# A change to a kernel

A Trainium2 kernel in raw Bass. Each change is traced through the code before it is run; then its result is given, and at the end why.

## The inputs

From the reference program:

~~~python
D_MODEL = 1024
BATCH = 1
SEQ = 512
DEPTH = 2
GRID_W = 64
CTX_LEN = 256
N_MIXERS = 2
RMS_EPS = 1e-6
RW_HEAD = 64
RW_WIDTH = D_MODEL
RW_HEADS = RW_WIDTH // RW_HEAD
W_LORA = 64
A_LORA = 64
RW_IN_COLS = 4 * RW_WIDTH + 2 * (W_LORA + A_LORA)
RW_MIX_COLS = 3 * RW_WIDTH + 2 * (W_LORA + A_LORA)
GN_EPS = 64e-5
DA_HEADS = 8
DA_HEAD = 64
DA_VHEAD = 2 * DA_HEAD
DA_QW = DA_HEADS * 2 * DA_HEAD
DA_VW = DA_HEADS * DA_VHEAD
DA_GW = DA_VW
DA_IN_COLS = 2 * DA_QW + DA_VW + DA_GW
SUBLN_EPS = 1e-5
ROPE_THETA = 10000.0
ROPE_FREQS = DA_HEAD // 4
Q_BLOCK = 128
N_A = (DEPTH + 1) // 2
N_B = DEPTH // 2
EPS = 1e-6
N_MOD = 9
GROUP_W = 256
MIX_W = 4 * GROUP_W
FNET_HEADS = 4
FNET_HD = GROUP_W // FNET_HEADS
MLA_HEADS = 4
QK_NOPE = 64
QK_ROPE = 32
AXIS_ROPE = QK_ROPE // 2
V_HD = 64
Q_RANK = 192
KV_RANK = 128
ROPE_BASE = 10000.0
SGU_HEADS = 4
SGU_HD = GROUP_W // SGU_HEADS
SGU_CHUNK = 128
POOL_WINDOWS = (2, 4, 8, 16)
POOL_GROUPS = len(POOL_WINDOWS)
D_FF = 2816
OFF_F = 0
def setup_inputs(seed=0):
    out = dict(first_inputs(seed))
    for name, value in second_inputs(seed + 1).items():
        if name != "x":
            out[name + "_2"] = value
    return out
def setup_inputs(seed=0):
    import zlib
    import numpy as np
    out = dict(_drawn_inputs(seed))
    spreads = {}
    factors = {'norm_g': 6.042,
     'rw_w2': 44.588,
     'rw_a0': 7.036,
     'rw_a2': 7.198,
     'rw_gn_g': 64.0,
     'rw_gn_b': 64.0,
     'da_qn': 42.377,
     'da_kn': 49.826,
     'da_lam': 8.0,
     'da_subln': 177.336,
     'ctx_2': 64.0,
     'c_ctx_2': 20.191,
     'g_ffn1_2': 21.368,
     'g_q_2': 200.0,
     'w_uq_2': 10.314,
     'g_kv_2': 200.0,
     'g_sgu_2': 29.208,
     'b_sgu_2': 200.0,
     's_pool_2': 22.52,
     'g_ffn2_2': 22.216,
     'rw_kk': 6.877,
     'b_ada_2': 8.0,
     'w13_ffn1_2': 4.157,
     'w2_ffn1_2': 4.194,
     'g_mix_2': 6.58,
     'w_in_2': 2.972,
     'w_fnet_2': 23.799,
     'w_ukv_2': 3.398,
     'w_sgu_2': 8.0,
     'w_pool_2': 8.0,
     'w_out_2': 2.939,
     'w13_ffn2_2': 4.161,
     'w2_ffn2_2': 4.17}
    for name, (base, spread) in spreads.items():
        noise = np.random.default_rng([zlib.crc32(name.encode()), seed]).standard_normal(out[name].shape)
        drawn = base * np.exp(spread * noise) if base else spread * noise
        out[name] = jnp.asarray(drawn.astype(out[name].dtype))
    for name, factor in factors.items():
        out[name] = (out[name] * factor).astype(out[name].dtype)
    return out
~~~

## The kernel

This version passes the check below. Parts that the changes do not touch are left out, as marked.

~~~python
import math
from contextlib import ExitStack
import concourse.bass as bass
import numpy as np
from concourse import mybir
from concourse.alu_op_type import AluOpType as ALU
F32 = mybir.dt.float32
F32R = mybir.dt.float32r
ACT = mybir.ActivationFunctionType
AX = mybir.AxisListType.X
P = 128
D = 1024
KT = D // P
LAT = 512
CTX = 256
T = LAT + CTX
# ... lines 17 to 19 left out
HD = 64
# ... lines 21 to 24 left out
DEPTH = 2
# ... lines 26 to 89 left out
    for name, L in (("dft_lat", LAT), ("dft_ctx", CTX)):
# ... lines 91 to 93 left out
        both = np.stack([np.cos(a) * s, -np.sin(a) * s], 0).reshape(2, L // P, P, L)
# ... lines 95 to 97 left out
        for c0, L in BOTH:
# ... lines 99 to 104 left out
    out, at = {}, 0
# ... lines 106 to 121 left out
SIGNALS = (
# ... lines 123 to 126 left out
    "gate_silu_ready", "gate_squares_ready", "gelu_ready", "hat_done", "hat_ready", "head_done", "heads_copied",
    "heads_done", "k_norm_ready", "k_normed", "k_projected", "k_ready", "k_rstd_broadcast", "k_rstd_ready",
    "k_square_ready", "k_sum_done", "k_taken", "kv_copied", "kv_squares_ready", "lam_broadcast", "lam_exps",
# ... lines 130 to 132 left out
    "norm_gain_ready", "norm_out_ready", "norm_rstd_broadcast", "norm_rstd_ready", "norm_std_ready", "norm_sum_done",
    "normed_ready", "o_centred", "o_copied", "o_done", "o_ready", "o_rstd_broadcast", "o_rstd_ready", "o_scaled",
# ... lines 135 to 137 left out
    "q_heads_ready", "q_heads_rotated", "q_projected", "q_squares_ready", "q_taken", "qk_normed", "qk_roped",
# ... lines 139 to 144 left out
SHARED = {
# ... lines 146 to 160 left out
    "qk_rstd_ready": "norm_gain_ready",
# ... lines 162 to 166 left out
    "tile_done1": "normed_ready",
# ... lines 168 to 196 left out
    "da_x_lo_odd": "bonus_ready",
    "x_sums_made": "streams_ready",
    "x_sums_hi": "state_ready",
    "x_sums_lo": "scan_done",
# ... lines 201 to 206 stand in the diff
        self.h = stack.enter_context(nc.semaphore(name))
        self.name, self.base, self.per = name, 1, 1
    def at(self, i, k):
        return self.per * i + (self.base + k)
# ... lines 211 to 213 left out
    def mark(self, ins, sig=None):
        sig = sig or self.own
# ... lines 216 to 218 left out
    def __call__(self, ins, sig=None):
        sig = self.mark(ins, sig)
        self.eng.wait_ge(sig.h, sig.at(self.i, self.count[sig]))
    def end(self, before={}):
        for sig, n in self.count.items():
            n -= before.get(sig, 0)
            assert n == sig.per, f"{sig.name}: {n} a turn, stated {sig.per}"
class RowNorm:
    def __init__(self, K, C, at, buf):
        self.K, self.C, self.at, self.buf = K, C, at, [b[:, 0:C] for b in buf]
        sig = K.sig
        self.sq_ready, self.acc_ready, self.sum_done = sig("squares_ready"), sig("squares_added"), sig("norm_sum_done")
        self.std_ready, self.rec_ready, self.rstd_done = sig("norm_std_ready"), sig("norm_rstd_ready"), sig("norm_rstd_broadcast")
        self.std, self.rec = K.small[:, 0:C // P], K.small[:, 8:8 + C // P]
    def square(self, act, k):
        if k > 2:
            act.wait_ge(self.acc_ready.h, self.acc_ready.at(0, k - 2))
        self.K.nc.scalar.activation(self.buf[k and 1 + k % 2], self.K.x3(self.K.X)[:, k, 0:self.C], ACT.Square).then_inc(self.sq_ready.h, 1)
    def add(self, dve, L, k):
        dve.wait_ge(self.sq_ready.h, self.sq_ready.at(0, k + 1))
        L(self.K.nc.vector.tensor_tensor(self.buf[0], self.buf[0], self.buf[1 + k % 2], ALU.add), self.acc_ready)
    def add_first(self, pool):
        for k in range(1, KT - 2):
            pool.wait_ge(self.sq_ready.h, self.sq_ready.at(0, k + 1))
# ... lines 243 to 245 left out
    def add_last(self, dve, k):
        dve.wait_ge(self.acc_ready.h, self.acc_ready.at(0, k - 1))
        dve.wait_ge(self.sq_ready.h, self.sq_ready.at(0, k + 1))
        self.K.nc.vector.tensor_tensor(self.buf[0], self.buf[0], self.buf[1 + k % 2], ALU.add).then_inc(self.acc_ready.h, 1)
    def root(self, act):
        act.wait_ge(self.sum_done.h, self.sum_done.at(0, 1))
        self.K.nc.scalar.activation(self.std, self.K.PS[:, self.at:self.at + self.C // P], ACT.Sqrt, bias=self.K.const("eps")[:, 0:1],
                                    scale=1.0 / D).then_inc(self.std_ready.h, 1)
    def reciprocal(self, dve, L):
        dve.wait_ge(self.std_ready.h, self.std_ready.at(0, 1))
        L.mark(self.K.nc.vector.reciprocal(self.rec, self.std), self.rec_ready)
    def spread(self, pe, free, b, n):
        pe.wait_ge(*free)
        self.K.keep_awake(b, n)
        pe.wait_ge(self.acc_ready.h, self.acc_ready.at(0, KT - 1))
        mm, PS, at = self.K.nc.tensor.matmul, self.K.PS, self.at
        for t in range(self.C // P):
            ins = mm(PS[:, at + t:at + t + 1], self.buf[0][:, t * P:t * P + P], self.K.const("ones")[:, 0:1], start=True, stop=True)
        ins.then_inc(self.sum_done.h, 1)
        self.K.keep_awake(b, 1)
        pe.wait_ge(self.rec_ready.h, self.rec_ready.at(0, 1))
        for t in range(self.C // P):
            ins = mm(PS[:, at + t * P:at + t * P + P], self.rec[:, t:t + 1].broadcast_to([P, P]), self.K.const("ident"), start=True, stop=True)
        ins.then_inc(self.rstd_done.h, 1)
    def end(self):
        self.K.advance(KT, self.sq_ready)
        self.K.advance(KT - 1, self.acc_ready)
        self.K.advance(1, self.sum_done, self.std_ready, self.rec_ready, self.rstd_done)
class Kernel:
    def __init__(self, nc, stack, dram):
# ... lines 276 to 281 left out
        self.phase_at, _ = offsets(phase_tables())
# ... lines 283 to 285 left out
        self.mods = self.sb(stack, "mods", 192 * 2)
        self.small = self.sb(stack, "small", 512)
        self.PS = stack.enter_context(nc.psum_tensor("banks", [P, 8 * PSUM_BANK], F32))
# ... lines 289 to 300 left out
    def mixer_buffers(self, scope, tag, wkv=False):
        self.arena_n = 24448 + T
        self.mixer_at = (self.nc.sbuf_base + 31) // 32 * 32
        self.HN = self.sb(scope, f"x_normed_{tag}", KT * T)
# ... lines 305 to 308 left out
    def overlay(self, tag, sizes):
        return [self.nc.alloc_sbuf_tensor_at(f"{name}_{tag}", [P, n], F32R, offset=self.mixer_at + 4 * at)[:, :] for name, n, at in sizes]
    def prefetch(self, sp, n, src):
        sp.dma_start(self.land[n], src).then_inc(self.sig(f"w_ready{n}", 16).h, 16)
    def keep_awake(self, b, n):
        for _ in range(n):
            self.nc.tensor.matmul(self.PS[:, b * 512:b * 512 + 256], self.const("ident"), self.consts[:, 0:256], start=True, stop=True)
    def sig(self, name, per=1):
        s = self.signals[name]
        s.per = per
        return s
    def advance(self, turns, *sigs):
        for s in sigs:
            s.base += s.per * turns
# ... lines 323 to 326 left out
        at, n = self.const_at[name]
        return self.consts[:, at:at + n]
    def par(self, name):
        at, n = PARAM_AT[name]
# ... lines 331 to 334 left out
        out, at = [], 0
        for n in sizes:
            out.append(region[:, at:at + n])
            at += n
        assert at <= region.shape[1], (at, region.shape)
        return out
# ... lines 341 to 348 stand in the diff
        U, _ = self.carve(self.rwkv_arena()[9], [3 * 772, 772])
        U = U.rearrange("p (j n) -> p j n", n=772)
        sil = self.small[:, 128:128 + 32 * KT].rearrange("p (k n) -> p k n", n=32)
        rows = self.ring[:, 4352:4352 + 2 * P].rearrange("p (s n) -> p s n", n=P)
        std, rec = self.small[:, 0:8], self.small[:, 8:16]
        A = self.small[:, 48:64].rearrange("p (k c) -> p k c", c=2)
        mods = self.mods[:, 0:96].rearrange("p (t c) -> p t c", c=2)
        shift, scale = mods[:, 0:8], mods[:, 8:16]
# ... lines 357 to 363 stand in the diff
        wkv_loaded, lw_ready = sig("wkv_consts_loaded", 16), sig("lora_in_ready", 16)
        pair_w = [sig(n, 16) for n in ("pair_w_ready", "pair_w_ready_r", "pair_w_ready_v", "pair_w_ready_g")]
        w_ready = [sig(f"first_w_ready{n}", 16) for n in range(TILES)]
        silu_ready, zeroed = sig("silu_ready"), sig("silu_zeroed")
# ... lines 368 to 374 stand in the diff
        x_hi, x_lo, lora_read = sig("rw_x_hi"), sig("rw_x_lo"), sig("lora_tile_read")
        w_hi, w_lo, of_keys = sig("rw_w_hi", 4), sig("rw_w_lo", 4), (slice(P, 2 * P), slice(0, P))
        quarter = lambda x: [self.signals[n].h for n in SIGNALS[x::4]]
        with nc.Block() as block:
            @block.sync
            def _(sp):
                sp.dma_start(self.consts[:, :], self.dram["consts"]).then_inc(consts_loaded.h, 16)
                sp.dma_start(self.params[:, :], self.dram["params"]).then_inc(params_loaded.h, 16)
                sp.dma_start(X[:, :, 0:LAT], self.dram["x_t"]).then_inc(x_loaded.h, 16)
                sp.dma_start(X[:, :, LAT:T], self.dram["ctx_t"]).then_inc(x_loaded.h, 16)
            @block.tensor
            def _(pe):
                for h in quarter(0):
                    pe.sem_inc(h, 1)
            @block.scalar
            def _(act):
                for h in quarter(1):
                    act.sem_inc(h, 1)
            @block.vector
            def _(dve):
                for h in quarter(2):
                    dve.sem_inc(h, 1)
            @block.gpsimd
            def _(pool):
                for h in quarter(3):
                    pool.sem_inc(h, 1)
# ... lines 401 to 407 stand in the diff
                    sp.dma_start(W_pair[:, :, col * P:col * P + P], self.dram["rw_pair"][0][:, :, col * P:col * P + P]).then_inc(ready.h, 16)
                sp.dma_start(self.wkv_consts[:, :], self.dram["wkv_consts"]).then_inc(wkv_loaded.h, 16)
# ... lines 410 to 449 stand in the diff
                act.wait_ge(consts_loaded.h, consts_loaded.at(0, 16))
                act.wait_ge(zeroed.h, zeroed.at(0, 1))
                nc.scalar.activation(sil[:, :, 0:2], self.par("silu_in")[:, 0:16].rearrange("p (k c) -> p k c", c=2), ACT.Silu).then_inc(silu_ready.h, 1)
                nc.scalar.activation(self.par("silu_in")[:, 16:32], self.par("silu_in")[:, 16:32], ACT.Silu)
                def take_rows(n):
                    act.wait_ge(rows_done.h, rows_done.at(n, 4))
                    if n >= 2:
                        act.wait_ge(turned.h, turned.at(n - 2, 1))
                    nc.scalar.copy(rows[:, n % 2], row_bank).then_inc(rows_copied.h, 1)
# ... lines 459 to 489 stand in the diff
                dve.wait_ge(params_loaded.h, params_loaded.at(0, 16))
# ... lines 491 to 525 stand in the diff
        n_hn, n_ring, n_y = KT * T, 2 * FT * 256, KT * T
        YHt, YLt, WHt, WLt = self.overlay(name, [
            ("y_hi", n_hn, 0), ("y_lo", n_y, n_hn + n_ring + n_y), ("o_w_hi", 4096, n_hn + n_ring + 2 * n_y), ("o_w_lo", 4096, n_hn + n_ring + 2 * n_y + 4096)])
        YH, YL = (t[:, 0:KT * C].rearrange("p (k n) -> p k n", n=C) for t in (YHt, YLt))
        WH, WL = (t.rearrange("p (s k n) -> p s k n", s=2, n=256) for t in (WHt, WLt))
# ... lines 531 to 534 left out
        sig, mm = self.sig, nc.tensor.matmul
# ... lines 536 to 538 left out
        bank = lambda m, c0, n: PS[:, 2 * (m % 4) * 512 + c0:2 * (m % 4) * 512 + c0 + n]
        halves = lambda k: slice(2 * k, 2 * k + 2)
        with nc.Block() as block:
            @block.sync
            def _(sp):
                for dst, from_, ready in also["first"]:
                    sp.dma_start(dst, from_).then_inc(ready.h, 16)
                for g in range(2, G):
                    sp.wait_ge(w_lo.h, w_lo.at(0, 2 + g))
                    sp.dma_start(land[g], src[g]).then_inc(w_ready[g % 2].h, 16)
                for n, from_ in enumerate(also["next"]):
                    sp.wait_ge(w_lo.h, w_lo.at(0, 6 + n))
                    self.prefetch(sp, n, from_)
            @block.tensor
            def _(pe):
                def products(o, g, k, j, c0, n):
                    js = slice(j * P, j * P + P)
                    wh, wl = WH[:, g % 2, k, js], WL[:, g % 2, k, js]
                    xh, xl = YH[:, k, c0:c0 + n], YL[:, k, c0:c0 + n]
                    mm(o, wh, xh, start=k == 0, stop=False)
                    mm(o, wh, xl, start=False, stop=False)
                    return mm(o, wl, xh, start=False, stop=k == KT - 1)
                self.keep_awake(0, 4)
# ... lines 562 to 582 left out
            def _(act):
                def split(g):
                    act.wait_ge(w_ready[g % 2].h, w_ready[g % 2].at(g // 2, 16))
                    if g >= 2:
                        act.wait_ge(tile_done.h, tile_done.at(0, 2 * (g - 1)))
                    nc.scalar.copy(WH[:, g % 2], land[g]).then_inc(w_hi.h, 1)
                def square(m):
                    act.wait_ge(tile_out.h, tile_out.at(0, m + 1))
                    norm.square(act, m)
                act.wait_ge(w_ready[0].h, w_ready[0].at(0, 16))
                for k in range(KT):
                    if k % 2 == 0:
                        nc.scalar.copy(WH[:, 0, halves(k // 2)], land[0][:, halves(k // 2)]).then_inc(w_hi.h, 1)
                    nc.scalar.copy(YH[:, k], x[:, k]).then_inc(y_hi.h, 1)
                split(1)
                split(2)
                square(0)
                square(1)
                split(3)
                for m in range(2, KT):
                    square(m)
                norm.root(act)
            @block.vector
            def _(dve):
                def low(dst, full, high):
                    return nc.vector.tensor_tensor(dst, full, high.bitcast(F32), ALU.subtract)
# ... lines 609 to 638 left out
    def ffn(self, layer, which, segs, m, gain, tag, following):
# ... lines 640 to 643 left out
        shift, scale, gate = m(0), m(1), m(2)
# ... lines 645 to 669 left out
        order, held = [], []
        for kind, u in units:
            q = begin[kind, u]
            if kind == "g" and u < PLAIN:
                order += [q, q + 1, q + 2, q + 3]
            elif kind == "g":
                order += [q + P1] + held + [q + P2, q + P6, q + P5, q + P7]
# ... lines 677 to 709 left out
        A = self.small[:, 48:64].rearrange("p (k c) -> p k c", c=2)
        half = self.small[:, 32:48].rearrange("p (k c) -> p k c", c=2)
        tt, stt, mm = nc.vector.tensor_tensor, nc.vector.scalar_tensor_tensor, nc.tensor.matmul
        bank = lambda b, n=H: PS[:, b * 512:b * 512 + n]
        spans = [(0, C)] if C <= 512 else [(0, H), (H, H)]
        sig = self.sig
        gain_ready, half_ready, own = sig("norm_gain_ready"), sig("half_gate_ready"), sig("dve_order")
        hat_ready, full_ready, hi_ready, lo_ready = sig("normed_ready"), sig("norm_out_ready"), sig("x_hi_ready"), sig("x_lo_ready")
# ... lines 718 to 736 left out
        with nc.Block() as block:
            @block.sync
            def _(sp):
                for n, (kind, u, j) in list(enumerate(loads))[2:]:
                    sp.wait_ge(wlo.h, wlo.at(0, last_slot[n - 2] + 1))
                    if kind == "g":
                        src = self.dram[f"w13_{which}"][layer, u // (FT // 2), u % (FT // 2)].rearrange("p k n -> p (k n)")
                    else:
                        src = self.dram[f"w2_{which}"][layer, 2 * u + j]
                    sp.dma_start(land[n % 2], src).then_inc(w_ready[n % 2].h, 16)
                if following:
                    sp.wait_ge(wlo.h, wlo.at(0, Q))
                for n, src in enumerate(following):
                    self.prefetch(sp, n, src)
            @block.tensor
            def _(pe):
# ... lines 753 to 801 left out
                def second(slot):
                    _, c, part, _ = slots[slot]
                    ks = tiles_of(c)
                    if part == 0:
                        pe.wait_ge(glo.h, glo.at(0, ks[-1] + 1))
# ... lines 807 to 829 left out
            def _(pool):
                norm.add_first(pool)
            @block.scalar
            def _(act):
# ... lines 834 to 902 left out
                for k in range(KT):
                    act.wait_ge(hat_ready.h, hat_ready.at(0, k + 1))
# ... lines 905 to 920 left out
            def _(dve):
                def split(q):
# ... lines 923 to 926 left out
                    tt(SL[:, q % RING], raw(q), SH[:, q % RING].bitcast(F32), ALU.subtract).then_inc(wlo.h, 1)
# ... lines 928 to 934 left out
                    tt(out, x, y, ALU.subtract).then_inc(wsum.h, 1)
# ... lines 936 to 941 left out
                def g_low(u):
                    dve.wait_ge(ghi.h, ghi.at(0, u + 1))
                    tt(GL[:, u % GR], SG[u % 2], GH[:, u % GR].bitcast(F32), ALU.subtract).then_inc(glo.h, 1)
# ... lines 945 to 997 left out
                stt(A, scale, 1.0, gain.unsqueeze(2).broadcast_to([P, KT, 2]), ALU.add, ALU.mult).then_inc(gain_ready.h, 1)
                L.mark(nc.vector.tensor_scalar_mul(half, gate, 0.5), half_ready)
                def hat(k):
                    for c, c0, n, o, w in parts:
                        ins = stt(halves(F[k])[:, :, o:o + w], halves(X[:, k, c0:c0 + n]), A[:, k, c:c + 1],
                                  halves(PS[:, rstd_at + c0:rstd_at + c0 + n]), ALU.mult, ALU.mult)
                    ins.then_inc(hat_ready.h, 1)
                dve.wait_ge(gain_ready.h, gain_ready.at(0, 1))
# ... lines 1006 to 1009 left out
                for k in range(KT):
# ... lines 1011 to 1013 left out
                    tt(pair_of(AL, k), halves(F[k]), pair_of(AH, k).bitcast(F32), ALU.subtract).then_inc(lo_ready.h, 1)
# ... lines 1015 to 1041 left out
    def final(self, gain):
# ... lines 1043 to 1046 left out
        with nc.Block() as block:
            @block.vector
            def _(dve):
                for k in range(KT):
                    nc.vector.scalar_tensor_tensor(out[:, k], X[:, k, 0:LAT], gain[:, k:k + 1], PS[:, 6 * 512:7 * 512], ALU.mult, ALU.mult).then_inc(made.h, 1)
            @block.sync
            def _(sp):
                for k in range(KT):
                    sp.wait_ge(made.h, made.at(0, k + 1))
                    sp.dma_start(self.dram["out"][:, k], out[:, k]).then_inc(stored.h, 16)
                sp.wait_ge(stored.h, stored.at(KT - 1, 16))
# ... lines 1058 to 1074 left out
    def rwkv(self):
        nc, PS = self.nc, self.PS
        blk, ident = self.const("head_ones"), self.const("ident")
# ... lines 1078 to 1080 left out
        two = lambda ap: ap.rearrange("p (d n) -> p d n", d=2)
# ... lines 1082 to 1086 left out
        XH, XL, WH, WL = self.rw_split
# ... lines 1088 to 1118 left out
        bank = lambda b, n=512: PS[:, b * 512:b * 512 + n]
# ... lines 1120 to 1124 left out
        sig = self.sig
        w_ready, lw_ready, pads, more_ready = [sig(n, 16) for n in ("pair_w_ready", "pair_w_ready_r", "pair_w_ready_v", "pair_w_ready_g")], sig("lora_w_ready", 16), sig("pads_zeroed"), sig("pair_params_ready")
# ... lines 1127 to 1139 left out
        hat_done, hat_ready = sig("hat_done", 4), sig("hat_ready", 4)
# ... lines 1141 to 1151 left out
        rows_done, rows_copied, turned, cols_taken = sig("ada_row_done0", 4), sig("ada_row_copied0"), sig("ada_transposed0"), sig("ada_columns_taken")
        ada_added, back = sig("ada_tile_out0"), sig("residual_loaded", 32)
# ... lines 1154 to 1157 left out
        rows = spare[:, 0:2 * P].rearrange("p (s n) -> p s n", n=P)
        mods = self.mods[:, 32:96].rearrange("p (t c) -> p t c", c=2)
# ... lines 1160 to 1163 left out
        mm, tt, stt = nc.tensor.matmul, nc.vector.tensor_tensor, nc.vector.scalar_tensor_tensor
# ... lines 1165 to 1169 left out
        with nc.Block() as block:
            @block.sync
            def _(sp):
                for i in range(PAIRS):
# ... lines 1174 to 1179 left out
                    sp.dma_start(W2, self.dram["rw_lora2"][i]).then_inc(lw_ready.h, 16)
# ... lines 1181 to 1201 left out
            def _(pool):
                zero = lambda n: eps[:, 4:5].unsqueeze(2).broadcast_to([P, 3, n])
                for pad in (U[:, :, 0:1], U[:, :, LAT + 1:LAT + 3], U[:, :, T + 3:T + 4]):
                    ins = nc.gpsimd.tensor_tensor(pad, zero(pad.shape[2]), zero(pad.shape[2]), ALU.add)
                ins.then_inc(pads.h, 1)
                for i in range(PAIRS):
                    for j in range(3):
                        for e in range(2):
                            raw = MK[e][:, j].rearrange("p h d w n -> p h (d w n)")
                            pool.wait_ge(mk_copied.h, mk_copied.at(i, 2 * j + e + 1))
                            nc.gpsimd.tensor_tensor(raw, raw, mask_kb.unsqueeze(1).broadcast_to([P, 2, 256]), ALU.mult).then_inc(mk_masked.h, 1)
                    for e in range(2):
                        pool.wait_ge(mk_masked.h, mk_masked.at(i, 5 + e))
                        both = MK[e][:, :, :, 0, 1], MK[e][:, :, :, 1, 1]
                        nc.gpsimd.tensor_tensor(both[0], both[0], both[1], ALU.add).then_inc(mk_summed.h, 1)
            @block.tensor
            def _(pe):
                def project(i, j):
                    b, col = proj_bank[j], columns_of[j]
                    pe.wait_ge(w_lo.h, w_lo.at(i, j + 1))
                    for c0, n in BOTH:
                        o = PS[:, b * 512 + c0:b * 512 + c0 + n]
                        for kt in range(KT):
                            wh, wl, xh, xl = WH[j % 2][:, kt], WL[:, kt, col * P:col * P + P], XH[kt][:, c0:c0 + n], XL[:, kt, c0:c0 + n]
# ... lines 1226 to 1250 left out
                def broadcast(b, stat, done):
                    for n in range(NB):
                        for h in range(2):
                            ins = mm(PS[half(h), b * 512 + n * P:b * 512 + n * P + P], stat[:, 2 * n + h:2 * n + h + 1].broadcast_to([P, HD]),
                                     ident, start=True, stop=True)
# ... lines 1256 to 1258 left out
                def beside_scan(i, nxt, gn):
# ... lines 1260 to 1269 left out
                    pe.wait_ge(lw_ready.h, lw_ready.at(nxt, 16))
# ... lines 1271 to 1310 left out
                def tile_rows(n):
                    pe.wait_ge(ada_ready[n % 2].h, ada_ready[n % 2].at(n // 2, 16))
                    if n:
                        pe.wait_ge(rows_copied.h, rows_copied.at(n - 1, 1))
                    for kt in range(KT):
                        for g in range(4):
                            ins = mm(bank(6, P)[32 * g:32 * g + 32, :], sil[:, kt, :], ada_w[n % 2][:, kt, g * P:g * P + P],
                                     start=kt == 0, stop=kt == KT - 1)
                            if kt == KT - 1:
                                ins.then_inc(rows_done.h, 1)
                        if kt % 2:
                            yield 0.5
                def tile_turn(n):
                    pe.wait_ge(rows_copied.h, rows_copied.at(n, 1))
                    if n:
                        pe.wait_ge(cols_taken.h, cols_taken.at(n - 1, 1))
                    nc.tensor.transpose(bank(7, P), rows[:, n % 2], ident).then_inc(turned.h, 1)
                    yield 0.3
# ... lines 1329 to 1446 left out
                def blocks_of(i):
# ... lines 1448 to 1485 left out
                    for e in range(2):
                        pe.wait_ge(hat_ready.h, hat_ready.at(i, e + 1))
                        y_products(i, e, (2,), y2_done)
                        time_major_hats(i, e, (2,), 4 * e + 3)
                    for e in range(2):
                        pe.wait_ge(y_ready.h, y_ready.at(i, e + 1))
                        pe.wait_ge(y2_ready.h, y2_ready.at(i, e + 1))
                        pe.wait_ge(hat_ready.h, hat_ready.at(i, 2 + e + 1))
# ... lines 1494 to 1541 left out
            def _(act):
                def take_rows(n):
                    act.wait_ge(rows_done.h, rows_done.at(n, 4))
                    if n >= 2:
                        act.wait_ge(turned.h, turned.at(n - 2, 1))
                    nc.scalar.copy(rows[:, n % 2], bank(6, P)).then_inc(rows_copied.h, 1)
                def take_columns(n):
                    act.wait_ge(turned.h, turned.at(n, 1))
                    nc.scalar.copy(mods[:, 4 * n:4 * n + 4], bank(7, P).rearrange("p (j c) -> p j c", c=32)[:, :, 0:2]).then_inc(cols_taken.h, 1)
                def take_projection(i, j):
# ... lines 1552 to 1554 left out
                    nc.scalar.activation(U[:, j, LAT + 3:T + 3], PS[:, b + LAT:b + T], ACT.Copy, scale=half_mu).then_inc(u_copied.h, 1)
# ... lines 1556 to 1561 left out
                def deviations(gn):
                    act.wait_ge(ovar_done.h, ovar_done.at(gn, 1))
                    nc.scalar.activation(ostd, bank(2, 12), ACT.Sqrt, bias=eps[:, 2:3], scale=1.0 / HD).then_inc(ostd_ready.h, 1)
                def streams_of(i, gn):
# ... lines 1566 to 1573 left out
                    for d in range(2):
                        nc.scalar.activation(fac[:, d], aD[:, d], ACT.Identity, bias=more[:, i, 6:7], scale=pair[:, i, KAW:KAW + 1]).then_inc(fac_ready.h, 1)
                    for d in range(2):
                        act.wait_ge(ls_ready.h, ls_ready.at(i, d + 1))
                        nc.scalar.activation(with_own[d], chunks(Ls[:, d]), ACT.Exp, scale=-DECAY_C).then_inc(exp_ready.h, 1)
# ... lines 1579 to 1660 left out
            def _(dve):
# ... lines 1662 to 1676 left out
                def remainder(i, j, half, L):
                    dve.wait_ge(w_hi.h, w_hi.at(i, j + 1))
                    ks, cs = slice(4 * half, 4 * half + 4), slice(columns_of[j] * P, columns_of[j] * P + P)
# ... lines 1680 to 1864 left out
    def diff_attention(self, gain, shift, scale_by):
        nc, PS = self.nc, self.PS
        HN = self.x3(self.HN)
        blk, ones, ident, eps = (self.const(n) for n in ("head_ones", "ones", "ident", "eps"))
        rot = self.const("rot_da")
        lam_init = 0.8 - 0.6 * math.exp(-0.3 * 1)
        scale = HD ** -0.5
        QT, HEADS, QK_N = LAT // P, DA_HEADS, LAT + T
        Yf, rope, QKf, raw, sq, VGf, Pf, attn, AT, O, On, junk, lams, ada_w, rows = self.carve(
# ... lines 1874 to 1884 left out
        AT = AT.rearrange("p (s t n) -> p s t n", s=2, n=P)
# ... lines 1886 to 1891 left out
        WL, WH = (t.rearrange("p (k n) -> p k n", n=512) for t in (WLt, WHt))
        XH, XL = [(first, second)[k // 4][:, T * (k % 4):T * (k % 4) + T] for k in range(KT)], self.x3(XLt)
# ... lines 1894 to 1900 left out
        bank = lambda b, n=512: PS[:, b * 512:b * 512 + n]
        ada_w = ada_w.rearrange("p (k n) -> p k n", n=512)
        W_free = [self.ring[:, 4096 * s:4096 * s + 4096].rearrange("p (k n) -> p k n", n=512) for s in range(2)]
        rows = rows.rearrange("p (s n) -> p s n", n=P)
# ... lines 1905 to 1909 left out
        mm, tt, stt = nc.tensor.matmul, nc.vector.tensor_tensor, nc.vector.scalar_tensor_tensor
        sig = self.sig
        gain_ready, hat_ready, hn_ready = sig("da_gain_ready"), sig("da_hat_ready"), sig("da_normed_ready")
# ... lines 1913 to 1915 left out
        x_hi, w_hi, w_lo = sig("da_x_hi"), sig("da_w_hi", 4), sig("da_w_lo", 4)
        x_lo = [sig("da_x_lo"), sig("da_x_lo_odd")]
        k_done, q_done, vg_done = sig("k_projected"), sig("q_projected"), sig("vg_projected", NB)
        k_copied, q_copied, vg_copied, gate_ready = sig("k_taken"), sig("q_taken"), sig("vg_taken", NB), sig("da_gate_ready")
        stat_done, std_ready, rec_ready, bc_done = sig("qk_sums_done"), sig("qk_std_ready"), sig("qk_rstd_ready"), sig("qk_rstd_broadcast", 4)
# ... lines 1921 to 1925 left out
        ada_ready, rows_done, rows_copied = sig("ada_w_ready0", 16), sig("ada_row_done0", 4), sig("ada_row_copied0")
        turned, cols_taken = sig("ada_transposed0"), sig("ada_columns_taken")
# ... lines 1928 to 1934 left out
        X, A, rstd = self.x3(self.X), small[:, 52:68].rearrange("p (k c) -> p k c", c=2), bank(2, T)
        at, n_rope = self.phase_at["rope_da"]
        with nc.Block() as block:
# ... lines 1938 to 2149 left out
            def _(act):
                def take_rows(n):
                    act.wait_ge(rows_done.h, rows_done.at(n, 4))
                    if n >= 2:
                        act.wait_ge(turned.h, turned.at(n - 2, 1))
                    nc.scalar.copy(rows[:, n % 2], ada_bank).then_inc(rows_copied.h, 1)
# ... lines 2156 to 2288 left out
            def _(pool):
                for k in range(1, KT, 2):
                    pool.wait_ge(x_hi.h, x_hi.at(0, k + 1))
                    nc.gpsimd.tensor_tensor(XL[:, k], HN[:, k], XH[k].bitcast(F32), ALU.subtract).then_inc(x_lo[1].h, 1)
            @block.vector
            def _(dve):
# ... lines 2295 to 2297 left out
                def hat(k):
                    for c, (c0, n) in enumerate(BOTH):
                        ins = stt(HN[:, k, c0:c0 + n], X[:, k, c0:c0 + n], A[:, k, c:c + 1], rstd[:, c0:c0 + n], ALU.mult, ALU.mult)
                    ins.then_inc(hat_ready.h, 1)
# ... lines 2302 to 2437 left out
    def mixing(self, layer, last, gain, shift, scale, gate, following):
# ... lines 2439 to 2441 left out
        nb, S = C // P, len(segs)
        X, HH, HL = self.x3(self.X), self.x3(self.HH), self.x3(self.HL)
        ones, ident, blk, eps, rot = (self.const(n) for n in ("ones", "ident", "head_ones", "eps", "rot_mla"))
# ... lines 2445 to 2450 left out
        N_IN, N_OUT, IN_TILES = 6, 4, 11
# ... lines 2452 to 2480 left out
        A = self.small[:, 48:64].rearrange("p (k c) -> p k c", c=2)
# ... lines 2482 to 2485 left out
        bank = lambda b, n=512: PS[:, b * 512:b * 512 + n]
        half = lambda c: slice(HD * c, HD * c + HD)
        qs = lambda qt: slice(qt * P, qt * P + P)
        mm, tt, stt = nc.tensor.matmul, nc.vector.tensor_tensor, nc.vector.scalar_tensor_tensor
# ... lines 2490 to 2504 left out
        sig = self.sig
# ... lines 2506 to 2508 left out
        hat_ready, hi_ready, lo_ready = sig("normed_ready"), sig("x_hi_ready"), sig("x_lo_ready")
# ... lines 2510 to 2528 left out
        with nc.Block() as block:
            @block.sync
            def _(sp):
                def load_in(g):
                    sp.wait_ge(w_lo.h, w_lo.at(0, 2 * g - 2))
                    sp.dma_start(slots[g % 2], self.dram["w_in"][layer, g].rearrange("p j k n -> p (j k n)")).then_inc(w_ready[g % 2].h, 16)
                def table(n):
                    at, size = self.phase_at[names[n]]
                    sp.dma_start(tabs[n], self.dram["tables"][:, at:at + size]).then_inc(tables[min(n, 3)].h, 16)
                table(0)
                sp.dma_start(mixw, self.dram["mix_w"][layer]).then_inc(mixw_ready.h, 16)
                load_in(2)
                for n in (1, 2):
                    table(n)
                load_in(3)
                load_in(4)
                load_in(5)
                def load_out(g):
                    sp.wait_ge(w_lo.h, w_lo.at(0, (10, 11, 13, 15)[g]))
                    sp.dma_start(slots[g % 2], self.dram["w_out"][layer, g].rearrange("p k n -> p (k n)")).then_inc(w_ready[g % 2].h, 16)
                load_out(0)
                sp.wait_ge(piece_done.h, piece_done.at(0, last_w + 1))
                for n in (3, 4):
                    table(n)
                for g in range(1, N_OUT):
                    load_out(g)
                for n, src in enumerate(following):
                    sp.wait_ge(w_lo.h, w_lo.at(0, IN_TILES + 6 + 2 * n))
                    self.prefetch(sp, n, src)
# ... lines 2558 to 2590 left out
            def _(pe):
# ... lines 2592 to 2595 left out
                def first_tiles():
                    for k in range(KT):
                        pe.wait_ge(lo_ready.h, lo_ready.at(0, k + 1))
                        for i in range(3):
                            if k == 0:
                                pe.wait_ge(w_lo.h, w_lo.at(0, i + 1))
                            wh, wl = split_tile(i)
# ... lines 2603 to 2891 left out
                def hat(k):
                    if k >= 4:
                        dve.wait_ge(lo_ready.h, lo_ready.at(0, k - 3))
                    for c, (c0, n) in enumerate(BOTH):
                        ins = stt(STAGE[k % 4][:, c0:c0 + n], X[:, k, c0:c0 + n], A[:, k, c:c + 1], bank(6, T)[:, c0:c0 + n], ALU.mult, ALU.mult)
                    ins.then_inc(hat_ready.h, 1)
# ... lines 2898 to 3001 left out
def build(nc, dram):
    with ExitStack() as stack:
        K = Kernel(nc, stack, dram)
        mods = K.mods[:, :].rearrange("p (t c) -> p t c", c=2)
# ... lines 3006 to 3065 left out
        two = w2[:, 20:22].transpose(0, 2, 3, 1, 4).reshape(DEPTH, 1, P, 2048)
# ... lines 3067 to 3120 left out
~~~

## The check

Each version is built for the chip and then run in the instruction-level simulator with its race detector on. The run must end, and the outputs must be finite and agree with the reference within bounds. A version can fail by a data race, a semaphore race, a deadlock, NaN or inf, wrong values, a read of memory that it has not written, or a refusal by the build. The simulator fills memory that was never written with NaN and refuses most reads of bytes that still belong to an earlier tile.

## Change 1, to the kernel above

~~~diff
--- before.py
+++ after.py
@@ -201,6 +201,8 @@
     "w_sums_made": "t_ready",
     "products_copied": "x_ready",
     "products_added": "u_copied",
+    "lora_w_hi": "q_taken",
+    "lora_w_lo": "k_taken",
 }
 class Signal:
     def __init__(self, nc, stack, name):
@@ -341,8 +343,12 @@
     def opening(self):
         nc, PS = self.nc, self.PS
         X, HN = self.x3(self.X), self.x3(self.HN)
-        TILES = 4
-        tile_at = (8192, 12288, 4096, 0)
+        TILES, HK = 4, KT // 2
+        order = (0, 2, 1, 3)
+        LH, LL = (t.rearrange("p (k n) -> p k n", n=256) for t in self.overlay(
+            "opening", [("lora_w_hi", 2048, KT * T + 4608), ("lora_w_lo", 2048, KT * T + 7424)]))
+        two = lambda k: slice(2 * k, 2 * k + 2)
+        tile_at = (4608, 8704, 12800, 20480)
         W = [self.arena[:, at:at + 4096].rearrange("p (k n) -> p k n", n=512) for at in tile_at]
         W_lora = self.ring[:, 7424:9472].rearrange("p (k n) -> p k n", n=256)
         W_pair = self.ring[:, 0:4096].rearrange("p (k n) -> p k n", n=512)
@@ -357,7 +363,8 @@
         gain, bias = self.par("norm_g")[:, 0:8], self.par("ada_b")
         ident, ones, eps = self.const("ident"), self.const("ones"), self.const("eps")[:, 0:1]
         bank = lambda b, n=512: PS[:, b * 512:b * 512 + n]
-        row_bank, turn_bank, rstd_bank = bank(6, P), bank(7, P), 4
+        row_bank, rstd_bank = bank(6, P), 4
+        turn_bank = lambda s: bank(7, 2 * P)[:, P * (s % 2):P * (s % 2) + P]
         mm, tt = nc.tensor.matmul, nc.vector.tensor_tensor
         sig = self.sig
         consts_loaded, params_loaded, x_loaded = sig("consts_loaded", 16), sig("params_loaded", 16), sig("x_loaded", 32)
@@ -368,7 +375,8 @@
         rows_done, rows_copied, turned, added = sig("ada_row_done0", 4), sig("ada_row_copied0"), sig("ada_transposed0"), sig("ada_tile_out0")
         sq_ready, acc_ready = sig("squares_ready"), sig("squares_added")
         sum_done, std_ready, rec_ready, rstd_done = sig("norm_sum_done"), sig("norm_std_ready"), sig("norm_rstd_ready"), sig("norm_rstd_broadcast")
-        hat_ready, gain_ready = sig("normed_ready"), sig("norm_gain_ready")
+        hat_ready, gain_ready = sig("normed_ready"), sig("norm_gain_ready", 2)
+        lora_hi, lora_lo = sig("lora_w_hi", 4), sig("lora_w_lo", 4)
         hn_a, hn_v = sig("even_normed_ready"), sig("odd_normed_ready")
         own = sig("dve_order")
         XH, XL, WH, WL = self.rw_split
@@ -401,7 +409,7 @@
         with nc.Block() as block:
             @block.sync
             def _(sp):
-                for n in range(TILES):
+                for n in order:
                     sp.dma_start(W[n], self.dram["ada_w0"][n]).then_inc(w_ready[n].h, 16)
                 sp.dma_start(W_lora, self.dram["rw_lora"][0]).then_inc(lw_ready.h, 16)
                 for ready, col in zip(pair_w, (1, 0, 2, 3)):
@@ -410,40 +418,50 @@
                 sp.wait_ge(wkv_loaded.h, wkv_loaded.at(0, 16))
             @block.tensor
             def _(pe):
-                def tile_rows(n):
+                def tile_rows(s):
+                    n = order[s]
                     pe.wait_ge(w_ready[n].h, w_ready[n].at(0, 16))
-                    if n:
-                        pe.wait_ge(rows_copied.h, rows_copied.at(n - 1, 1))
+                    if s:
+                        pe.wait_ge(rows_copied.h, rows_copied.at(s - 1, 1))
                     for kt in range(KT):
                         for g in range(4):
                             ins = mm(row_bank[32 * g:32 * g + 32, :], sil[:, kt, :], W[n][:, kt, g * P:g * P + P], start=kt == 0, stop=kt == KT - 1)
                             if kt == KT - 1:
                                 ins.then_inc(rows_done.h, 1)
-                def tile_turn(n):
-                    pe.wait_ge(rows_copied.h, rows_copied.at(n, 1))
-                    if n:
-                        pe.wait_ge(added.h, added.at(n - 1, 1))
-                    nc.tensor.transpose(turn_bank, rows[:, n % 2], ident).then_inc(turned.h, 1)
+                def tile_turn(s):
+                    pe.wait_ge(rows_copied.h, rows_copied.at(s, 1))
+                    if s >= 2:
+                        pe.wait_ge(added.h, added.at(s - 2, 1))
+                    nc.tensor.transpose(turn_bank(s), rows[:, s % 2], ident).then_inc(turned.h, 1)
                 pe.wait_ge(silu_ready.h, silu_ready.at(0, 1))
                 pe.wait_ge(consts_loaded.h, consts_loaded.at(0, 16))
+                tile_rows(0)
+                tile_turn(0)
                 pe.wait_ge(acc_ready.h, acc_ready.at(0, KT - 1))
                 for b in range(NB):
                     ins = mm(bank(rstd_bank)[:, b:b + 1], HN[:, 0, b * P:b * P + P], ones[:, 0:1], start=True, stop=True)
                 ins.then_inc(sum_done.h, 1)
+                self.keep_awake(0, 1)
                 pe.wait_ge(rec_ready.h, rec_ready.at(0, 1))
                 for b in range(NB):
                     ins = mm(bank(rstd_bank, T)[:, b * P:b * P + P], rec[:, b:b + 1].broadcast_to([P, P]), ident, start=True, stop=True)
                 ins.then_inc(rstd_done.h, 1)
-                for n in range(TILES):
-                    tile_rows(n)
-                    tile_turn(n)
-                pe.wait_ge(lw_ready.h, lw_ready.at(0, 16))
+                for s in range(1, TILES):
+                    tile_rows(s)
+                    tile_turn(s)
+                self.keep_awake(0, 2)
                 for k in range(KT):
-                    pe.wait_ge((hn_a, hn_v)[k % 2].h, (hn_a, hn_v)[k % 2].at(k // 2, 1))
+                    if k % 2 == 0:
+                        pe.wait_ge(lora_lo.h, lora_lo.at(0, k // 2 + 1))
+                    pe.wait_ge(x_lo.h, x_lo.at(0, k + 1))
                     for j in range(2):
+                        wh, wl = LH[:, k, j * P:j * P + P], LL[:, k, j * P:j * P + P]
                         for c, (c0, n) in enumerate(BOTH):
-                            ins = mm(bank(2 * j + c, n), W_lora[:, k, j * P:j * P + P], HN[:, k, c0:c0 + n], start=k == 0, stop=k == KT - 1)
-                    ins.then_inc(lora_read.h, 1)
+                            o, xh, xl = bank(2 * j + c, n), XH[k][:, c0:c0 + n], XL[:, k, c0:c0 + n]
+                            mm(o, wh, xh, start=k == 0, stop=False)
+                            mm(o, wh, xl, start=False, stop=False)
+                            ins = mm(o, wl, xh, start=False, stop=k == KT - 1)
+                ins.then_inc(lora_read.h, 1)
             @block.scalar
             def _(act):
                 act.wait_ge(params_loaded.h, params_loaded.at(0, 16))
@@ -459,31 +477,53 @@
                 act.wait_ge(x_loaded.h, x_loaded.at(0, 32))
                 for k in range(KT):
                     nc.scalar.activation(HN[:, k], X[:, k], ACT.Square).then_inc(sq_ready.h, 1)
+                take_rows(0)
                 act.wait_ge(sum_done.h, sum_done.at(0, 1))
                 nc.scalar.activation(std[:, 0:NB], bank(rstd_bank, NB), ACT.Sqrt, bias=eps, scale=1.0 / D).then_inc(std_ready.h, 1)
-                for n in range(TILES):
-                    take_rows(n)
-                act.wait_ge(gain_ready.h, gain_ready.at(0, 1))
-                for k in range(0, KT, 2):
+                def modulate(k):
+                    act.wait_ge(gain_ready.h, gain_ready.at(0, k // HK + 1))
                     act.wait_ge(hat_ready.h, hat_ready.at(0, k + 1))
                     for c, (c0, n) in enumerate(BOTH):
                         ins = nc.scalar.activation(HN[:, k, c0:c0 + n], HN[:, k, c0:c0 + n], ACT.Identity, bias=shift[:, k, c:c + 1], scale=A[:, k, c:c + 1])
                     ins.then_inc(hn_a.h, 1)
-                for k in range(KT):
+                def x_high(k):
                     act.wait_ge((hn_a, hn_v)[k % 2].h, (hn_a, hn_v)[k % 2].at(k // 2, 1))
                     nc.scalar.copy(XH[k], HN[:, k]).then_inc(x_hi.h, 1)
+                def lora_high(k):
+                    act.wait_ge(lw_ready.h, lw_ready.at(0, 16))
+                    nc.scalar.copy(LH[:, two(k)], W_lora[:, two(k)]).then_inc(lora_hi.h, 1)
+                take_rows(1)
+                modulate(0)
+                x_high(0)
+                take_rows(2)
+                x_high(1)
+                modulate(2)
+                lora_high(0)
+                take_rows(3)
+                x_high(2)
+                lora_high(1)
+                x_high(3)
+                modulate(4)
+                lora_high(2)
+                x_high(4)
+                x_high(5)
+                lora_high(3)
+                modulate(6)
+                x_high(6)
+                x_high(7)
                 for j in range(2):
                     act.wait_ge(pair_w[j].h, pair_w[j].at(0, 16))
                     nc.scalar.copy(WH[j], W_pair[:, :, of_keys[j]]).then_inc(w_hi.h, 1)
-                act.wait_ge(lora_read.h, lora_read.at(0, KT))
+                act.wait_ge(lora_read.h, lora_read.at(0, 1))
                 nc.scalar.copy(U[:, 1, 1:1 + LAT], bank(2))
                 nc.scalar.copy(U[:, 1, LAT + 3:T + 3], bank(3, CTX))
             @block.vector
             def _(dve):
                 L = Chain(dve, own)
-                def add_bias(n):
-                    dve.wait_ge(turned.h, turned.at(n, 1))
-                    L(tt(mods[:, 4 * n:4 * n + 4], turn_bank.rearrange("p (j c) -> p j c", c=32)[:, :, 0:2],
+                def add_bias(s):
+                    n = order[s]
+                    dve.wait_ge(turned.h, turned.at(s, 1))
+                    L(tt(mods[:, 4 * n:4 * n + 4], turn_bank(s).rearrange("p (j c) -> p j c", c=32)[:, :, 0:2],
                          bias[:, 4 * n:4 * n + 4].unsqueeze(2).broadcast_to([P, 4, 2]), ALU.add), added)
                 nc.vector.memset(sil, 0.0).then_inc(zeroed.h, 1)
                 L(nc.vector.memset(U[:, 0:2, :], 0.0))
@@ -491,35 +531,63 @@
                 for k in range(1, KT):
                     dve.wait_ge(sq_ready.h, sq_ready.at(0, k + 1))
                     L(tt(HN[:, 0], HN[:, 0], HN[:, k], ALU.add), acc_ready)
+                add_bias(0)
                 dve.wait_ge(std_ready.h, std_ready.at(0, 1))
                 L(nc.vector.reciprocal(rec[:, 0:NB], std[:, 0:NB]), rec_ready)
-                dve.wait_ge(rstd_done.h, rstd_done.at(0, 1))
-                for k in range(KT):
+                def hat(k):
                     tt(HN[:, k], X[:, k], bank(rstd_bank, T), ALU.mult).then_inc(hat_ready.h, 1)
-                for n in range(TILES):
-                    add_bias(n)
-                L(nc.vector.scalar_tensor_tensor(A, scale, 1.0, gain.unsqueeze(2).broadcast_to([P, KT, 2]), ALU.add, ALU.mult), gain_ready)
-                dve.wait_ge(hat_ready.h, hat_ready.at(0, KT))
-                for k in range(1, KT, 2):
+                def gains(h):
+                    ks = slice(HK * h, HK * h + HK)
+                    L(nc.vector.scalar_tensor_tensor(A[:, ks], scale[:, ks], 1.0, gain[:, ks].unsqueeze(2).broadcast_to([P, HK, 2]), ALU.add, ALU.mult),
+                      gain_ready)
+                def modulate(k):
+                    dve.wait_ge(hat_ready.h, hat_ready.at(0, k + 1))
                     for c, (c0, n) in enumerate(BOTH):
                         ins = nc.vector.tensor_scalar(HN[:, k, c0:c0 + n], HN[:, k, c0:c0 + n], A[:, k, c:c + 1], shift[:, k, c:c + 1], ALU.mult, ALU.add)
                     ins.then_inc(hn_v.h, 1)
+                def x_low(k):
+                    dve.wait_ge(x_hi.h, x_hi.at(0, k + 1))
+                    tt(XL[:, k], HN[:, k], XH[k].bitcast(F32), ALU.subtract).then_inc(x_lo.h, 1)
+                dve.wait_ge(rstd_done.h, rstd_done.at(0, 1))
+                for k in range(HK):
+                    hat(k)
+                add_bias(1)
+                gains(0)
+                modulate(1)
+                modulate(3)
+                x_low(0)
+                hat(4)
+                x_low(1)
+                hat(5)
+                add_bias(2)
+                hat(6)
+                hat(7)
+                x_low(2)
+                add_bias(3)
+                gains(1)
+                x_low(3)
+                modulate(5)
+                modulate(7)
+                for k in range(HK, KT):
+                    x_low(k)
                 for j in range(2):
                     dve.wait_ge(w_hi.h, w_hi.at(0, j + 1))
                     tt(WL[:, :, of_keys[j]], W_pair[:, :, of_keys[j]], WH[j].bitcast(F32), ALU.subtract).then_inc(w_lo.h, 1)
-                for k in range(KT):
-                    dve.wait_ge(x_hi.h, x_hi.at(0, k + 1))
-                    dve.wait_ge(lora_read.h, lora_read.at(0, k + 1))
-                    tt(XL[:, k], HN[:, k], XH[k].bitcast(F32), ALU.subtract).then_inc(x_lo.h, 1)
+                dve.wait_ge(lora_read.h, lora_read.at(0, 1))
                 nc.vector.tensor_copy(U[:, 0, 1:1 + LAT], bank(0))
                 L(nc.vector.tensor_copy(U[:, 0, LAT + 3:T + 3], bank(1, CTX)))
                 self.advance(L.count[own], own)
+            @block.gpsimd
+            def _(pool):
+                for k in range(4):
+                    pool.wait_ge(lora_hi.h, lora_hi.at(0, k + 1))
+                    nc.gpsimd.tensor_tensor(LL[:, two(k)], W_lora[:, two(k)], LH[:, two(k)].bitcast(F32), ALU.subtract).then_inc(lora_lo.h, 1)
         self.advance(1, consts_loaded, params_loaded, x_loaded, wkv_loaded, lw_ready, *w_ready, silu_ready, zeroed,
-                     sum_done, std_ready, rec_ready, rstd_done, gain_ready)
+                     sum_done, std_ready, rec_ready, rstd_done, gain_ready, lora_hi, lora_lo, lora_read)
         self.advance(TILES, rows_done, rows_copied, turned, added)
         self.advance(KT // 2, hn_a, hn_v)
         self.advance(KT - 1, acc_ready)
-        self.advance(KT, hat_ready, sq_ready, x_hi, x_lo, lora_read)
+        self.advance(KT, hat_ready, sq_ready, x_hi, x_lo)
     def linear(self, name, x, segs, gate, C_norm, norm_at, also):
         nc, PS, X = self.nc, self.PS, self.x3(self.X)
         C, G = segs[-1][0] + segs[-1][1], 4
~~~

### Trace

1. The diff, hunk by hunk.
- SHARED: `lora_w_hi` uses `q_taken`, `lora_w_lo` uses `k_taken`.
- Buffers: overlays LH at `KT * T + 4608` and LL at `KT * T + 7424`, 2048 words each. `tile_at` becomes (4608, 8704, 12800, 20480). Tile order is 0, 2, 1, 3.
- `turn_bank(s)`: two 128-column halves of bank 7.
- `gain_ready` gets 2 per turn; `lora_hi` and `lora_lo` get 4.
- SP loads the tiles in `order`.
- PE: row tile 0 moves before the norm sums, `keep_awake` on bank 0 is added, and the LoRA product becomes three terms into banks 0 to 3 with one `lora_read` increment.
- ACT and DVE: interleaved modulate, split and copy work on HN, XH, XL, A and mods.
- Pool: new block producing LL.
- `advance` lists change.

2. Overlays. `linear` places the ring after HN (`n_hn`, then `n_ring = 2 * FT * 256`, which is 11264 for FT = 22). LH is then ring 4608..6656 and LL is ring 7424..9472. W_pair holds 0..4096, rows 4352..4608, W_lora 7424..9472. LH touches none of them. LL is exactly W_lora. Is that destructive? Pool writes `LL[:, two(k)]` from `W_lora[:, two(k)]` element for element, after `lora_hi` says ACT has copied those columns. ACT's later `lora_high` reads other columns. This closes by slice: k = 0 covers 0..512, k = 3 covers 1536..2048 of the 2048. The DMA write reaches Pool through ACT's `lw_ready` wait and `lora_hi`.

3. Arena tiles: 4608..8704, 8704..12800, 12800..16896, 20480..24576; the end is below 24448 + 768 = 25216. The places of XH, WH, WL and U are left out. Only U's first memset (no wait) and the early XH writes depend on them. U and the unused `_` of the carve take 3088 words, and the hole 16896..20480 has 3584; 4608 is six XH tiles of 768. Those numbers are consistent with a placement around the buffers, but no printed line fixes it. WH and WL are written after ACT has taken all four rows.

4. XL. The old code held `x_low` behind `lora_read`, when the products read HN; that fits XL lying over HN. Now PE reads only XH and XL, so dropping the wait needs only that HN[k] has no later reader. `x_low(k)` waits for `x_hi` at k + 1, so ACT's `copy(XH[k], HN[:, k])` is complete. The old squares are gone too, because `hat` follows `rstd_done`, which follows the PE sum over `HN[:, 0]`. No reader of HN[k] remains.

5. Modulation values. `add_bias(s)` writes mods 4n..4n+4: s=0 gives shift 0-3, s=1 gives n=2, mods 8..12, scale 0-3. `gains(0)` follows and makes A[0:4]. s=2 gives shift 4-7, s=3 scale 4-7, then `gains(1)`. ACT `modulate(4)` waits `gain_ready` at 4//4+1 = 2. DVE `modulate(1)` and `(3)` follow `gains(0)`, which L waited on; 5 and 7 follow `gains(1)`. Every k gets its own columns.

6. Semaphore counts. `gain_ready` increments 2, `advance(1)` with per 2 adds 2. `lora_hi` and `lora_lo` increment 4, advanced 4. `lora_read` increments once and advances 1. `hn_a` gets 4 increments from k = 0, 2, 4, 6, `hn_v` 4 from 1, 3, 5, 7. `x_hi` and `x_lo` get 8 each, in rising k on both engines (x_low order 0,1,2,3,4..7). Each has one incrementing engine. `q_taken` and `k_taken` are used by the attention part; whether another opening name also maps to them is left out.

7. Does anything wait in a circle? PE: rows 0, turn 0 (needs ACT `take_rows(0)`, after the squares that wait on no PE work), then `acc_ready`. DVE adds squares, `add_bias(0)` needs `turned` 1, then `std_ready`; ACT's Sqrt needs `sum_done`, which PE gives after `acc_ready` only. Then rec, rstd, hats 0-3. Middle trip: ACT `take_rows(1)`, PE `tile_turn(1)`, `add_bias(1)`, `gains(0)`, ACT `modulate(0)`, `x_high(0)`, `take_rows(2)`. DVE `x_low(1)` needs `x_high(1)`, after `take_rows(2)`, which needs only PE rows 2. DVE `x_low(2)` needs `x_high(2)`, after `take_rows(3)`; PE rows 3 needs `rows_copied` of 2 and its tile, and turn 2 before it needs `added` of 0. ACT `modulate(4)` needs `gains(1)`, which needs `x_low(2)` and `add_bias(3)`, both already enabled. DVE `x_low(3)` needs `x_high(3)`, issued before `modulate(4)`. Last: `x_high(5)` needs `modulate(5)`, issued before the final x_low loop. No cycle.

8. PE LoRA loop. At k = 0 it waits `lora_lo` 1 and `x_lo` 1; at k = 7, `x_lo` 8 and `lora_lo` 4 (waited at k = 6). LH and XH completion come through Pool and DVE. Banks 0..3 each hold one group: start on `wh, xh` at k = 0, stop on `wl, xh` at k = 7. `keep_awake(0, 2)` writes bank 0 before that on the same queue; TensorE matmuls complete in program order, and the k = 0 start overwrites. The last matmul's increment covers all, and ACT and DVE copy only after it.

9. Bank 7. Half 0 for s = 0, 2, half 1 for 1, 3. Bytes: `tile_turn(s)` waits `added` of s - 2, so no half is overwritten before it is read. The Trainium skill's PSUM page says two engines must not touch one bank and quadrant at once, even at different columns. So is turn s+1 ordered against `add_bias(s)`?
- Turn 1 against add_bias(0): PE waits `rec_ready`, which DVE gives after add_bias(0) has been waited on. Ordered.
- Turn 2 against add_bias(1): `rows_copied` 2 follows ACT `modulate(0)`, which waits `gains(0)`, after add_bias(1). Ordered.
- Turn 3 against add_bias(2): `take_rows(3)` follows `x_high(1)`, `modulate(2)`, `lora_high(0)`; none waits for `added` of 2. Nothing orders this pair.

10. How near is that pair in time? From `turned` 2, PE must run 32 row matmuls of tile 3, whose load is last in `order`, and ACT must copy, before turn 3. DVE meanwhile has at most a few hats and splits ahead of the small add_bias(2); `x_low(1)` needs `x_high(1)` right after `take_rows(2)`. The read is likely to finish several microseconds before. The bytes are disjoint, so a detector on bytes sees nothing; one that demands an order per bank would report it.

11. Operands. Pool reads and writes SBUF only. The transpose output stays fp32 in PSUM. `W_lora` fp32 minus LH viewed as F32 into an F32R overlay has the same form as Pool's XL subtraction elsewhere. rstd banks 4 and 5 stay untouched by PE while hats 4..7 read them: later PE writes go to 0..3, 6, 7.

12. Weighing. The only fault candidate on printed lines is the unordered bank sharing of turn 3 and add_bias(2), with disjoint columns and a wide time gap. Second are the unprinted arena offsets. The riskiest new access, the in-place LL write over W_lora, is closed by `pool.wait_ge(lora_hi.h, lora_hi.at(0, k + 1))`. The forecast is a pass, with a race on bank 7 as the main alternative.

Verdict before the run: it passes the check (chance of passing: 69 in 100).

### Result

The version failed with a data race.

~~~text
PsumBankConflict: PSUM bank conflict (core 0): PE WRITE(banks) and the earlier DVE READ(banks) both use PSUM bank 7, partitions 0-31, and nothing orders them: the earlier instruction is DVE instruction #26 and engine PE is only synchronized with DVE instructions through #19.
Prior Instruction I-658 : DVE TensorTensor wait:S[ada_transposed0]>=4 out=[dt.float32@mods_set+8:[[384, 128], [1, 8]]] in=[dt.float32@banks_set+3584:[[4096, 128], [32, 4], [1, 2]], dt.float32@params_set+57:[[411, 128], [1, 4], [0, 2]]] op=AluOpType.add  update:S[ada_tile_out0]++1
Current Instruction I-416 :  PE Matmult wait:S[ada_tile_out0]>=3 out=[dt.float32@banks_set+3712:[[4096, 128], [1, 128]]] in=[dt.float32@consts_set:[[648, 128], [1, 128]], dt.float32@weight_ring_first_set+4480:[[11264, 128], [1, 128]]] start_tensor_calc=True stop_tensor_calc=True is_transpose=True tile_size=(128, 128) tile_position=(0, 0)  update:S[ada_transposed0]++1
~~~

## Trying a fix

Step 9 found it: I-416 is `tile_turn(3)`, writing `banks_set+3712`, the second half of bank 7; I-658 is `add_bias(2)`, reading from `banks_set+3584`. The wait `>=3` covers only `add_bias(1)`. Each turn must await the preceding read, whichever half.

~~~diff
--- before.py
+++ after.py
@@ -431,6 +431,6 @@
                 def tile_turn(s):
                     pe.wait_ge(rows_copied.h, rows_copied.at(s, 1))
-                    if s >= 2:
-                        pe.wait_ge(added.h, added.at(s - 2, 1))
+                    if s:
+                        pe.wait_ge(added.h, added.at(s - 1, 1))
                     nc.tensor.transpose(turn_bank(s), rows[:, s % 2], ident).then_inc(turned.h, 1)
                 pe.wait_ge(silu_ready.h, silu_ready.at(0, 1))
~~~

Turn 3 now waits for `ada_tile_out0` at 4, which `add_bias(2)` supplies. No circle arises: DVE reaches that read through `x_low(1)`, `x_high(1)` and `take_rows(2)`, none needing turn 3. `rows_done` for tile 3 also precedes the wait. No count or buffer changes. The remaining risk is a later fault that the stop hid, such as an arena overlap at offsets left out of print; the printed LoRA counts and banks agree. Chance of passing: 88 in 100.

The patched version passed the check.

The pass confirms that the missing order was the fault, and the wait on `added.at(s - 1, 1)` cures it; the patched version was not run on a chip. Turns 1 and 2 were already ordered, as step 9 traces, so only turn 3 gains an order. The patch closes the one overlap that the looser wait left open, which the bank does not allow: turn 3 can no longer start before `add_bias(2)` ends. It restores the order that `tile_turn` had before the change, so the two parts of the bank no longer gain anything; the rest of the change stays. The "halves" are 128 columns each, the first two quarters of the 512-column bank, so `banks_set+3712` is the second quarter and not the second half of bank 7.

## Why change 1 failed

The deciding rule is in the Trainium skill's PSUM page, and the message applies it: two engines need an order per bank and quadrant, whatever the columns. Before the change, `tile_turn` waited for `added.at(n - 1, 1)`, so each turn followed the preceding read of bank 7. The halves justified the looser wait for bytes, but not for the bank.

On a chip an actual overlap raises `PSUM_COLLISION` and can corrupt data; whether these two overlap was not run.

The trace in hindsight. Step 9 found the exact pair and wrote "Nothing orders this pair". Step 10 then set it aside: "The read is likely to finish several microseconds before". It also left open whether the detector looks at bytes or banks, and step 12 forecast a pass.

The assumption was that time and disjoint columns excuse a missing order. The check runs with a race detector and fails a version by a data race, and the page cited in step 9 says to guard by bank × quadrant, not address.

The margin had no sum behind it. After `x_high(1)`, DVE still had `x_low(1)` and `hat(5)` before `add_bias(2)`. ACT had `modulate(2)` and `lora_high(0)` before `take_rows(3)`. Step 10's "at most a few hats and splits" was not shown either: no wait puts DVE's `modulate(1)` and `modulate(3)` before `turned` 2. Step 10 named the load of tile 3 as last without putting a time on it, so "wide time gap" in step 12 was unsupported.

The second candidate, the arena offsets, did not fail: the patched version keeps them and passes.

To carry over. When two engines use one PSUM bank on the same 32-partition quadrant, check that every pair of their accesses there, reads and writes alike, is ordered, whatever columns each takes. A reuse wait that was loosened because the buffer was split inside one bank is a place to look. An unordered pair there decides the forecast, whatever time gap is estimated.
